# A change to a kernel

A Trainium2 kernel in raw Bass. Each change is traced through the code before it is run; then its result is given, and at the end why.

## The inputs

From the reference program:

~~~python
D_MODEL = 1024
BATCH = 1
SEQ = 256
DEPTH = 1
D_FF = 2816
F_GROUPS = 4
F_GROUP_CH = 128
F_WIDTH = F_GROUPS * F_GROUP_CH
DA_HEADS = 4
DA_HEAD_DIM = 64
DA_V_DIM = 2 * DA_HEAD_DIM
QK_WIDTH = DA_HEADS * 2 * DA_HEAD_DIM
V_WIDTH = DA_HEADS * DA_V_DIM
GATE_WIDTH = 2 * D_MODEL
IN_WIDTH = F_WIDTH + 2 * QK_WIDTH + V_WIDTH + GATE_WIDTH
REL_BUCKETS = 32
REL_MAX_DIST = 128
Q_BLOCK = 128
NORM_EPS = 1e-6
SUBLN_EPS = 1e-5
DEPTH_2 = 2
CHUNK = 64
N_A_LAYERS = DEPTH_2 // 2
N_B_LAYERS = DEPTH_2 - N_A_LAYERS
A_WIDTH = 2 * D_MODEL
A_GROUP_LEN = 128
A_HEAD_CH = 128
A_HEADS = A_WIDTH // A_HEAD_CH
B_HEAD_DIM = 64
B_HEADS = D_MODEL // B_HEAD_DIM
B_WIDTH = B_HEADS * B_HEAD_DIM
B_PREV_CHUNKS = 8
B_BAND = (B_PREV_CHUNKS + 1) * CHUNK
B_LEFT_PAD = B_PREV_CHUNKS * CHUNK
REL_CLIP = 256
N_REL = 2 * REL_CLIP + 1
EPS = 1e-6
NEG_INF = -1e30
_drawn_inputs = setup_inputs
def setup_inputs(seed=0):
    out = dict(first_inputs(seed))
    for name, value in second_inputs(seed + 1).items():
        if name != "x":
            out[name + "_2"] = value
    return out
def setup_inputs(seed=0):
    import zlib
    import numpy as np
    out = dict(_drawn_inputs(seed))
    spreads = {}
    factors = {'ffn1_norm': 4.879,
     'mix_norm': 2.947,
     'lambda_k1': 8.0,
     'lambda_q2': 8.0,
     'subln_g': 7.006,
     'ffn2_norm': 6.946,
     'a_norm_g_2': 3.753,
     'a_ln_g_2': 8.0,
     'a_ln_b_2': 8.0,
     'kv_norm_g_2': 8.0,
     'b_norm_g_2': 8.0,
     'final_norm_g_2': 2.843}
    for name, (base, spread) in spreads.items():
        noise = np.random.default_rng([zlib.crc32(name.encode()), seed]).standard_normal(out[name].shape)
        drawn = base * np.exp(spread * noise) if base else spread * noise
        out[name] = __import__('jax').numpy.asarray(drawn.astype(out[name].dtype))
    for name, factor in factors.items():
        out[name] = (out[name] * factor).astype(out[name].dtype)
    return out
~~~

## The kernel

This version passes the check below. Parts that the changes do not touch are left out, as marked.

~~~python
import itertools
from contextlib import ExitStack
import numpy as np
import concourse.bass as bass
from concourse import mybir
from concourse.alu_op_type import AluOpType as ALU
P = 128
TOK = 256
NT = TOK // P
D = 1024
KD = D // P
BC = 256
# ... lines 13 to 57 left out
WIDE = [("ffn1", k, i) for i in WIDE1 for k in ("gate", "up")] + [("ffn1", "gate", NF - 1)]
WIDE += [("mixin", k, 0) for k in ("q", "k", "uf")] + [("mixin", k, 1) for k in ("q", "k", "uf")]
WIDE += [("gates", k, i) for i in range(4) for k in ("ga", "gb")]
WIDE += [("ffn2", k, i) for i in range(1, NF) for k in ("gate", "up")]
WIDE += [("gmlp", k, i) for i in range(0, 7) for k in ("z", "u")] + [("gmlp", "z", 7)]
# ... lines 63 to 69 stand in the diff
RS_COL |= {(what, t): (c + t, 1) for t in range(NT) for what, c in (("first", 104), ("pair", 106))}
# ... lines 71 to 82 stand in the diff
    "x_in10": "x of token tile 1 loaded, its first half", "x_in11": "its second half",
    "first0": "first half of weight block 0 loaded", "first1": "first half of weight block 1 loaded",
    "xf0": "x^T of token tile 0 times the first gain, first half", "xf1": "its second half",
    "xf2": "that of token tile 1, first half", "xf3": "its second half",
    "gc_ps": "first gain by features in a bank", "gc": "and in SBUF", "rb": "powers of the first norm along columns",
    "hi_first": "hi part of the first half of block 1",
    "const_in": "lambda vectors, subln gain and DFT matrices loaded",
    "gain0": "norm gains loaded into GAIN[0]", "gain1": "norm gains loaded into GAIN[1]",
    "ident": "identity (2 steps)", "half": "the exponent -1/2",
    "pair0": "pairs of blocks multiplied for token tile 0", "pair_silu": "first gate of the second layer, tile 0",
# ... lines 93 to 112 left out
    "lam": "VectorE's steps of lambda", "lam_act": "exponentials of lambda",
    "m_q": "Q -> SBUF", "m_v": "V -> SBUF", "m_uf": "Fourier input -> SBUF",
    "m_s": "score banks", "m_add": "bias added", "m_max": "row maxima", "m_neg": "negated maxima",
    "m_exp": "exponentials", "m_rcp": "1 / row sums", "m_c2": "lambda / row sum", "m_t2": "second softmax scaled",
    "m_attn": "attention rows", "m_pT_ps": "attention transposed", "m_pT": "and in SBUF", "m_pv": "attention * V",
    "m_on": "o -> SBUF", "m_sq": "o squared", "m_ssq": "sums of o squared", "m_onn": "o normalised (4 a step)",
    "m_oT": "o transposed", "m_oT_hi": "its hi part", "m_oT_lo": "its lo part",
    "m_t1_ps": "half of the channel DFT", "m_t1a": "token tile 0 of all of it in SBUF (3)", "m_t1b": "token tile 1 (3)",
    "m_ft_ps": "half of the token DFT, cosine and sine part", "m_ft_cos": "all of the cosine part in SBUF (2)",
# ... lines 122 to 127 stand in the diff
    "a_mix": "tokens mixed", "a_zu": "b_s added",
    "b_hb": "relative bias loaded", "b_mask": "chunk mask in it", "b_k": "K -> SBUF", "b_q": "Q -> SBUF",
    "b_v": "V -> SBUF", "b_s": "score banks (4 an iteration)", "b_add": "bias added (3)", "b_max": "row maxima (2)",
    "b_neg": "negated maxima (2)", "b_exp": "exponentials (8)", "b_rcp": "1 / row sums", "b_p": "rows times them (2)",
    "b_pT_ps": "probabilities transposed (3)", "b_pTa": "banks G, U of them in SBUF (2)", "b_pTb": "bank R",
    "b_pv": "(probabilities * V)^T", "b_sz": "silu(z)",
}
def build(nc, T, out):
# ... lines 136 to 138 left out
    with ctx:
# ... lines 140 to 149 left out
        RAW = [sb(f"raw{s}", KD * BC) for s in range(NRAW)]
        HI_ALL, LO_ALL = sb("hi", NHL * KD * BC, f32r), sb("lo", NHL * KD * BC, f32r)
        HI, LO = ([a[:, s * KD * BC:(s + 1) * KD * BC] for s in range(NHL)] for a in (HI_ALL, LO_ALL))
        X = sb("residual", NT * D)
        XN = sb("xn", NT * D)
        xn1 = cursor[0] - 4 * D
        HH_LAST, HL_LAST = at("h_hi_last", 512, f32r, xn1), at("h_lo_last", 512, f32r, xn1 + 2 * KB)
        XT_ALL = sb("xT", 2 * KD * TOK, f32r)
        XT = [XT_ALL[:, c * KD * TOK:(c + 1) * KD * TOK] for c in range(2)]
        GAIN = [sb("gain0", D), sb("gain1", D)]
# ... lines 160 to 163 left out
        IDENT = sb("ident", P)
        ST = sb("stats", 112)
        HALF = sb("minus_half", 4)
        r0 = region(16 * KB)
        XK_ALL = at("xTk", 2 * KD * TOK, f32r, r0)
        XK = [XK_ALL[:, c * KD * TOK:(c + 1) * KD * TOK] for c in range(2)]
# ... lines 170 to 198 left out
        HB = at("bias2", HEADS2 * TOK, f32, a0)
        PTB = at("probsT", 4 * 3 * P, f32, a0 + 16 * KB)
        V2 = [at(f"v2_{b}", 512, f32, a0 + (22 + 2 * b if b < 3 else 36) * KB) for b in range(4)]
        HH2 = [at(f"h_hi_c{b}", 512, f32r, a0 + (28 + 2 * b) * KB) for b in range(2)]
        HL2 = [at(f"h_lo_c{b}", 512, f32r, a0 + (32 + 2 * b) * KB) for b in range(2)]
# ... lines 204 to 210 stand in the diff
        def v3(ap, a):
            return ap.rearrange("p (a c) -> p a c", a=a)
        def fbc(ap, n):
            return ap.unsqueeze(2).broadcast_to([ap.shape[0], ap.shape[1], n])
        def cols_of(w, j):
# ... lines 216 to 218 left out
        w_in, a_in, w_kv, w_qz = T["w_in"][0], T["a_w_in_2"][0], T["w_kv_2"], T["b_w_qz_2"][0]
        COLS = {("ffn1", "gate"): (T["ffn1_wg"][0], 0), ("ffn1", "up"): (T["ffn1_wu"][0], 0),
# ... lines 221 to 228 left out
        def load_block(sp, n):
# ... lines 230 to 235 left out
            if kind == "yab":
                dst = v3(RAW[s][:, :], KD)
                sp.dma_start(dst[:, 0:4, :], cols_of(T["w_fourier_out"][0], i)).then_inc(full[s], 16)
                sp.dma_start(dst[:, 4:8, :], cols_of(T["w_attn_out"][0], i)).then_inc(full[s], 16)
            elif (ph, kind) in ROWS:
                dst = RAW[s][:, :].rearrange("p (r c) -> p r c", r=2)
                sp.dma_start(dst, rows_of(ROWS[ph, kind], i)).then_inc(full[s], 16)
# ... lines 243 to 245 left out
        def load_half(sp, n, half):
            w, j = COLS[BLOCKS[n][:2]]
            rows = slice(4 * half, 4 * half + 4)
            sp.dma_start(v3(RAW[n][:, :], KD)[:, rows, :], cols_of(w, j + BLOCKS[n][2])[:, rows, :]).then_inc(
# ... lines 250 to 264 left out
        def hi(act, n):
            if n < NB:
                act.wait_ge(full[n % NRAW], LANDED[n])
                if n >= NHL:
                    act.wait_ge(S["used"], n - NHL + 1)
                act.activation(HI[n % NHL][:, :], RAW[n % NRAW][:, :], ACT.Copy).then_inc(S["hi"], 1)
        def lo(dve, n):
            if n < NB:
                dve.wait_ge(S["hi"], n + 1)
                dve.tensor_tensor(LO[n % NHL][:, :], RAW[n % NRAW][:, :], HI[n % NHL][:, :].bitcast(f32),
                                  ALU.subtract).then_inc(S["lo"], 1)
# ... lines 276 to 280 left out
        def lo_half(dve, n, half):
# ... lines 282 to 284 left out
            op = dve.tensor_tensor(LO[n % NHL][:, c], RAW[n % NRAW][:, c], HI[n % NHL][:, c].bitcast(f32), ALU.subtract)
            if half:
                op.then_inc(S["lo"], 1)
        def load_x(engine, t, c):
            engine.dma_start(X[:, t * D + c * 512:t * D + (c + 1) * 512],
                             T["x"][0, t * P:(t + 1) * P, c * 512:(c + 1) * 512]).then_inc(S[f"x_in{t}{c}"], 16)
        def load_gain_first(engine):
            engine.dma_start(G8, T[GAINS[0]][0].rearrange("(k p) -> k p", p=P)).then_inc(S["gain0"], 16)
# ... lines 293 to 299 stand in the diff
            wh, wl = v3(HI[n % NHL][:, :], KD), v3(LO[n % NHL][:, :], KD)
            for f in range(2):
                o = (other if f and other else bank)[:, f * TOK:(f + 1) * TOK]
                if f and other_free:
                    pe.wait_ge(*other_free)
                for k in range(nk):
                    if half_way and f == 0 and k == nk // 2:
                        pe.wait_ge(S["xt_lo"], half_way)
# ... lines 308 to 315 left out
        def wide_to_features(pe, b, banks, free, x=None):
# ... lines 317 to 331 left out
            of_lo(banks[0], slice(0, P), False).then_inc(S["wide"], 1)
            pe.wait_ge(*free[1])
            of_lo(banks[1], slice(P, 2 * P), True)
            of_hi(banks[1], slice(P, 2 * P), False).then_inc(S["used"], 1)
        def summed(b, f):
            return S["wide_sum"], 2 * NTHW[b] + f + 1
        def to_tokens(pe, n, bank, x, tiles=range(NT), half_way=0, ks=range(KD)):
            wh, wl = v3(HI[n % NHL][:, :], KD), v3(LO[n % NHL][:, :], KD)
            for t in tiles:
                o = bank[:, t * BC:(t + 1) * BC]
                for k in ks:
                    if half_way and k == KD // 2:
                        pe.wait_ge(S["xt_lo"], half_way)
# ... lines 345 to 349 left out
        def pair_to_tokens(pe, n, bank, x, t, half_way=0, ks=range(KD)):
# ... lines 351 to 353 left out
            for k in ks:
                if half_way and k == KD // 2:
                    pe.wait_ge(S["xt_lo"], half_way)
# ... lines 357 to 395 left out
        def contract_last(pe, ph, q=None):
            a, b = COUNT[ph] - 2, COUNT[ph] - 1
            contract_ready(pe, ph, a)
            contract_part(pe, ph, a, 0)
            contract_ready(pe, ph, b)
            contract_part(pe, ph, b, 0, (0,)).then_inc(S["acc_end"], 1)
            contract_part(pe, ph, b, 0, (1,)).then_inc(S["acc_end"], 1)
            contract_part(pe, ph, a, 1).then_inc(S["used"], 1)
            contract_part(pe, ph, b, 1, (0,)).then_inc(S["acc_end"], 1)
            if q is not None:
# ... lines 406 to 412 stand in the diff
                b = 2 * t + half
                pe.wait_ge(S["xn"], rows_done(g, t, half))
                for k in range(4):
                    c = t * D + (4 * half + k) * P
                    end = pe.transpose(xt_bank(q, b)[:, k * P:(k + 1) * P], XN[:, c:c + P], IDENT[:, :])
                end.then_inc(S["xt_ps"], 1)
        def busy(pe, n):
            for _ in range(n):
                pe.matmul(ACC[2][:, 0:P], IDENT[:, :], IDENT[:, :], start=True, stop=True)
# ... lines 422 to 426 left out
        def x_transposes(pe, t, half):
# ... lines 428 to 432 left out
            end.then_inc(S["xt_ps"], 1)
        def power_row(pe, t):
            c = RS_COL["norm", 0, t][0]
            pe.wait_ge(S["rsqrt"], RS_ORDER.index(("norm", 0, t)) + 1)
            pe.transpose(RB[t], ST[:, c:c + 1].broadcast_to([P, P]), IDENT[:, :]).then_inc(S["rb"], 1)
        def pe_start(pe):
# ... lines 439 to 441 left out
            pe.transpose(ACC[1][:, 0:KD], G8, IDENT[0:KD, 0:KD]).then_inc(S["gc_ps"], 1)
# ... lines 443 to 462 left out
            pe.wait_ge(S["xt_lo"], 3)
            to_tokens(pe, 1, U, XT, (1,), half_way=4).then_inc(S["used"], 1)
# ... lines 465 to 476 left out
        def pe_ffn(pe, ph, q, after=None):
            for i in range(NF):
# ... lines 479 to 486 left out
                if i == 0:
                    pe.wait_ge(S["silu"], H0[ph])
                    pe.wait_ge(S["xt_lo"], 4 * q + 1)
# ... lines 490 to 492 left out
                    pair_to_tokens(pe, n, G, XT, 0, ks=range(6, KD)).then_inc(S["pair0"], 1)
                    pe.wait_ge(S["xt_lo"], 4 * q + 3)
                    pair_to_tokens(pe, n, U, XT, 1, half_way=4 * q + 4).then_inc(S["used"], 2)
                else:
                    if ph == "ffn1":
                        if i == NF - 1:
                            wide_to_features(pe, (ph, "gate", i), (G, U), [summed((ph, "up", i - 1), f) for f in range(2)])
                        else:
                            pe.wait_ge(S["silu"], H0[ph] + i)
                            to_features(pe, n, G, XT).then_inc(S["used"], 1)
# ... lines 503 to 519 left out
                    if ph == "ffn1" and i == NF - 1:
                        to_features(pe, n + 1, G, XT, other=U, other_free=summed((ph, "gate", i), 1)).then_inc(S["used"], 1)
                    elif ph == "ffn1":
                        to_features(pe, n + 1, U, XT).then_inc(S["used"], 1)
# ... lines 524 to 606 left out
        def pe_mixin(pe):
            n = NTH["mixin", "v", 0]
            pe.wait_ge(S["lo"], n + 1)
            pe.wait_ge(S["xt_lo"], 4 + 1)
# ... lines 611 to 613 left out
            pair_to_tokens(pe, n, M, XT, 0, ks=range(6, KD)).then_inc(S["pair0"], 1)
            pe.wait_ge(S["xt_lo"], 4 + 3)
            pair_to_tokens(pe, n, ACC[1], XT, 1, half_way=4 + 4).then_inc(S["used"], 2)
# ... lines 617 to 637 left out
        def pe_gates(pe):
            def wide(kind, i, free):
                pe.wait_ge(S["lo"], NTH["gates", kind, i] + 1)
                wide_to_features(pe, ("gates", kind, i), GATE_BANKS[kind, i], free)
            def sums(kind, i):
                return [summed(("gates", kind, i), f) for f in range(2)]
            def branches(i, banks, free, other=None):
# ... lines 645 to 648 left out
                to_features(pe, n, banks[0], FT, 0, 4).then_inc(S["yab_f"], 1)
# ... lines 650 to 652 left out
                if other:
                    to_features(pe, n, banks[1], OT, 4, 4, other=other, first_half="g_half").then_inc(S["used"], 1)
                else:
                    to_features(pe, n, banks[1], OT, 4, 4).then_inc(S["used"], 1)
# ... lines 657 to 682 left out
        def one_to_tokens(pe, n, bank, place, t, ks=range(KD)):
# ... lines 684 to 691 left out
        def pe_gmlp(pe):
            n = NTH["vgate", "v", 0]
            pe.wait_ge(S["lo"], n + 2)
            pe.wait_ge(S["xt_lo"], 12 + 1)
            pair_to_tokens(pe, n, ACC[0], XT, 0, half_way=12 + 2).then_inc(S["pair0"], 1)
            pe.wait_ge(S["lo"], n + 3)
            pe.wait_ge(S["res"], 12)
# ... lines 699 to 702 left out
            pe.wait_ge(S["xt_lo"], 12 + 3)
            pair_to_tokens(pe, n, ACC[2], XT, 1, half_way=12 + 4).then_inc(S["used"], 2)
            pe.wait_ge(S["lo"], n + 4)
            one_to_tokens(pe, n + 3, ACC[1], 1, 0).then_inc(S["pair0"], 1)
            pair_to_tokens(pe, n + 2, ACC[3], XT, 1).then_inc(S["used"], 2)
            for m in (2, 3):
                pe.wait_ge(S["lo"], n + 2 * m + 2)
                pe.wait_ge(S["a_v"], 2 * (m - 2) + 1)
                pair_to_tokens(pe, n + 2 * m, VGB[m % 2][0], XT, 0).then_inc(S["pair0"], 1)
                pe.wait_ge(S["a_v"], 2 * (m - 2) + 2)
                pair_to_tokens(pe, n + 2 * m, VGB[m % 2][1], XT, 1).then_inc(S["used"], 2)
# ... lines 714 to 738 left out
            for i in range(2, 8):
# ... lines 740 to 750 left out
                else:
# ... lines 752 to 755 left out
                    to_features(pe, NTH[u], U, XT, other=G, first_half="u_half").then_inc(S["used"], 1)
            contract_last(pe, "gmlp", 4)
        PT_ORDER = [(U, G, R)] * 4
        WK = ((G, U), (ACC[1], ACC[2]), (ACC[2], ACC[3]), (ACC[0], ACC[1]))
# ... lines 760 to 782 left out
        def b_pT(pe, i):
            for bank in PT_ORDER[i]:
                pe.wait_ge(S["b_p"], 2 * i + 1 + (bank is R))
# ... lines 786 to 808 left out
                                skip_group_check=True)
            end.then_inc(S["b_pv"], 1)
        def pe_chunk(pe):
            n = NTH["chunk", "v", 0]
            pe.wait_ge(S["lo"], n + 1)
            pe.wait_ge(S["xt_lo"], 16 + 1)
            pe.wait_ge(S["lo"], n + 2)
            pair_to_tokens(pe, n, M, XK, 0, half_way=16 + 2, ks=range(0, 6))
            transposes(pe, 4, 1)
# ... lines 818 to 831 stand in the diff
            wide(("chunk", "k", 1), WK[1], ((S["b_v"], 2), summed(("chunk", "q", 0), 0)), XK_ALL)
            wide(("chunk", "q", 1), WQ[1], (summed(("chunk", "q", 0), 1), summed(("chunk", "z", 0), 1)))
            b_pT(pe, 0)
            pe.wait_ge(S["lo"], n + 9)
            pair_to_tokens(pe, n + 7, M, XK, 0).then_inc(S["pair0"], 1)
            pe.wait_ge(*summed(("chunk", "k", 1), 0))
            pair_to_tokens(pe, n + 7, ACC[1], XK, 1).then_inc(S["used"], 2)
# ... lines 839 to 870 left out
        def half_row(t, c):
            return slice(t * D + c * 512, t * D + (c + 1) * 512)
        def square(act, g, t, c):
            act.activation(SA[:, :] if (t, c) == (1, 0) else XN[:, half_row(t, c)], X[:, half_row(t, c)], ACT.Square,
                           scale=D ** -0.5,
                           accum_out=ST[:, 4 * g + 2 * t + c:4 * g + 2 * t + c + 1]).then_inc(S["ssq"], 1)
        def variance(dve, g, t):
            dve.wait_ge(S["ssq"], squares_done(g, t))
            c = RS_COL["norm", g, t][0]
# ... lines 880 to 882 left out
        def power(pool, what):
            c, w = RS_COL[what]
            pool.wait_ge(S["var"], RS_ORDER.index(what) + 1)
            pool.tensor_tensor(ST[:, c:c + w], ST[:, c:c + w], HALF[:, 0:w], ALU.pow).then_inc(S["rsqrt"], 1)
        def power_first(pool, t):
# ... lines 888 to 895 stand in the diff
            for n in range(2):
                dve.scalar_tensor_tensor(out=dst[:, half_row(t, n)], in0=X[:, half_row(t, n)], scalar=ST[:, c:c + 1],
                                         in1=GAIN[g % 2][:, n * 512:(n + 1) * 512], op0=ALU.mult,
                                         op1=ALU.mult).then_inc(S["xn"], 1)
        def add_acc(dve, t, c, scale):
            dve.scalar_tensor_tensor(out=X[:, half_row(t, c)], in0=ACC[2 * t + c][:, :], scalar=scale,
                                     in1=X[:, half_row(t, c)], op0=ALU.mult, op1=ALU.add).then_inc(S["res"], 1)
        def xt_dst(x, b):
            t, half = b // 2, b % 2
            return v3(x[:, :], KD)[:, 4 * half:4 * half + 4, t * P:(t + 1) * P]
        def xt_hi(act, q, x, b):
            act.wait_ge(S["xt_ps"], 4 * q + b + 1)
            act.activation(xt_dst(x[0], b), v3(xt_bank(q, b)[:, :], 4), ACT.Copy).then_inc(S["xt_hi"], 1)
        def xt_lo(dve, q, x, b):
# ... lines 910 to 915 stand in the diff
            dve.wait_ge(S["xt_ps"], b + 1)
            dve.tensor_tensor(xf(b), v3(XBANK[b][:, :], 4), fbc(GC[:, 4 * (b % 2):4 * (b % 2) + 4], P),
                              ALU.mult).then_inc(S[f"xf{b}"], 1)
        def normed(b):
            return v3(XTN[:, b * 512:(b + 1) * 512], 4)
        def norm_first(dve, b):
            dve.wait_ge(S["rb"], b // 2 + 1)
            dve.wait_ge(S[f"xf{b}"], 1)
            dve.tensor_tensor(normed(b), xf(b), RB[b // 2].unsqueeze(1).broadcast_to([P, 4, P]), ALU.mult).then_inc(S["xn"], 1)
        def xt_hi_first(act, b):
            act.wait_ge(S["xn"], b + 1)
            act.activation(xt_dst(XT[0], b), normed(b), ACT.Copy).then_inc(S["xt_hi"], 1)
        def xt_lo_first(dve, b):
            dve.wait_ge(S["xt_hi"], b + 1)
            dve.tensor_tensor(xt_dst(XT[1], b), normed(b), xt_dst(XT[0], b).bitcast(f32), ALU.subtract).then_inc(S["xt_lo"], 1)
        def h_hi(act, ph, i):
# ... lines 932 to 936 left out
            if ph in ("ffn1", "ffn2") and i == 0:
                act.wait_ge(S["hT"], 1 if ph == "ffn1" else 2)
                act.activation(HH[:, :], M[:, :], ACT.Copy).then_inc(S["hh"], 1)
# ... lines 940 to 943 left out
            act.activation(h_parts(ph, i)[0][:, :], H[:, :], ACT.Copy).then_inc(S["hh"], 1)
        LAST = D + 512
        def act_end(act):
            act.wait_ge(S["gain1"], 16 * 4)
            for c, bank in enumerate((G, U)):
                act.activation(bank[:, :], GAIN[1][:, c * 512:(c + 1) * 512], ACT.Copy).then_inc(S["end_gain"], 1)
            for t, c in ((0, 0), (0, 1), (1, 0)):
                act.wait_ge(S["res"], 16 + 2 * t + c + 1)
                square(act, 7, t, c)
            for n, k in enumerate((31, 108)):
                act.wait_ge(S["res"], 19 + n + 1)
                cols = slice(LAST + n * BC, LAST + (n + 1) * BC)
                act.activation(XN[:, cols], X[:, cols], ACT.Square, scale=D ** -0.5,
                               accum_out=ST[:, k:k + 1]).then_inc(S["ssq"], 1)
            k = RS_COL["norm", 7, 1][0]
            act.wait_ge(S["rsqrt"], RS_ORDER.index(("norm", 7, 1)) + 1)
            act.wait_ge(S["end_xg"], 1)
            o = XN[:, half_row(1, 0)]
# ... lines 962 to 969 stand in the diff
                    square(act, g, t, c)
                hi(act, n + 2 + t)
                xt_hi(act, q, x, 2 * t)
                xt_hi(act, q, x, 2 * t + 1)
        def wide_act(act, b, banks, dst, f, scale=1.0):
            if f:
                act.wait_ge(S["used"], NTH[b] + 1)
            else:
                act.wait_ge(S["wide"], NTHW[b] + 1)
            act.activation(dst[:, f * TOK:(f + 1) * TOK], banks[f][:, TOK:512], ACT.Copy,
                           scale=scale).then_inc(S["wide_r"], 1)
        def act_ffn2(act):
# ... lines 982 to 998 left out
            for half, (h, count, hh) in enumerate((("f_h", 1, "f_hh"), ("h", H0["ffn2"] + NF, "hh"))):
                c = slice(half * TOK, (half + 1) * TOK)
                act.wait_ge(S[h], count)
                act.activation(HH_LAST[:, c], H[:, c], ACT.Copy).then_inc(S[hh], 1)
# ... lines 1003 to 1020 left out
        def act_ffn(act, ph):
            for i in range(NF if ph == "ffn1" else 1):
# ... lines 1023 to 1043 left out
                else:
# ... lines 1045 to 1047 left out
                    else:
                        for t in range(NT):
                            c = slice(t * BC, (t + 1) * BC)
                            k = RS_COL["norm", 0, t][0]
                            act.activation(SA[:, c], G[:, c], ACT.Silu, scale=ST[:, k:k + 1]).then_inc(S[("silu_first", "silu")[t]], 1)
# ... lines 1053 to 1074 left out
        def t1_act(act, n):
            act.wait_ge(S["m_t1_ps"], n)
            for bank, dst, sem in ((M, SA, "m_t1a"), (R, SB, "m_t1b")):
                half = bank[:, 0:4 * NCH].rearrange("p (g c k) -> p g c k", g=2, c=2)
                full = dst[:, :].rearrange("p (g c k) -> p g c k", g=2, c=2)
                act.activation(full[:, :, :, 0:NCH], half, ACT.Copy).then_inc(S[sem], 1)
                for c, sign in enumerate((1.0, -1.0)):
                    act.activation(full[:, :, c, NCH:P], half[:, :, c, 63:0:-1], ACT.Copy, scale=sign).then_inc(S[sem], 1)
        def m_pT_act(act, j):
# ... lines 1084 to 1086 left out
            act.activation(PT1[0][:, :], ACC[0][:, :], ACT.Copy).then_inc(S["m_pT"], 1)
            act.wait_ge(S["m_pT_ps"], 2 * j + 2)
            act.activation(PT1[1][:, :], ACC[1][:, :], ACT.Copy).then_inc(S["m_pT"], 1)
# ... lines 1090 to 1093 left out
        def ft_cos_act(act, j):
# ... lines 1095 to 1099 left out
            act.activation(y[:, :, 0:NCOS], cos, ACT.Copy).then_inc(S["m_ft_cos"], 1)
            act.activation(y[:, :, NCOS:TOK], cos_back, ACT.Copy).then_inc(S["m_ft_cos"], 1)
        def ft_hi_act(act, j):
            act.wait_ge(S["m_ft"], 2 * j + 2)
            act.activation(FT[0][:, 2 * j * TOK:2 * (j + 1) * TOK], FTS[:, :], ACT.Copy).then_inc(S["m_ft_hi"], 1)
        def oT_act(act, j):
            act.wait_ge(S["m_oT"], j + 1)
            act.activation(OT[0][:, 2 * j * TOK:2 * (j + 1) * TOK], OTB[j][:, :], ACT.Copy).then_inc(S["m_oT_hi"], 1)
        def m_v_act(act, t):
# ... lines 1109 to 1112 left out
            act.activation(V1[t][:, :], (M, ACC[1])[t][:, :], ACT.Copy).then_inc(S["m_v"], 1)
# ... lines 1114 to 1148 left out
        def act_gates(act):
# ... lines 1150 to 1199 left out
            for half, (h, hh) in enumerate((("g_h", "g_hh"), ("h", "hh"))):
                c = slice(half * TOK, (half + 1) * TOK)
                act.wait_ge(S[h], H0["gates"] + 4 if half else 1)
                act.activation(HH_LAST[:, c], H[:, c], ACT.Copy).then_inc(S[hh], 1)
# ... lines 1204 to 1209 left out
        def act_pair(act, n):
# ... lines 1211 to 1216 left out
            def square_x(m, t, c):
                act.wait_ge(S["res"], 8 + 2 * t + c + 1)
# ... lines 1219 to 1235 left out
        def act_gmlp(act):
# ... lines 1237 to 1296 left out
            act.activation(HH_LAST[:, 0:TOK], H[:, 0:TOK], ACT.Copy).then_inc(S["last_hh"], 1)
# ... lines 1298 to 1300 left out
            act.activation(HH_LAST[:, TOK:512], H[:, TOK:512], ACT.Copy).then_inc(S["hh"], 1)
        def act_chunk(act):
            n = NTH["chunk", "v", 0]
            def v(i):
# ... lines 1305 to 1308 left out
                act.activation(V2[i][:, :], (M, ACC[1])[i % 2][:, :], ACT.Copy).then_inc(S["b_v"], 1)
# ... lines 1310 to 1337 left out
            def p_t(i):
                if i:
                    act.wait_ge(S["b_pv"], i)
                for bank in PT_ORDER[i]:
                    if bank is not R:
                        two = slice(2, 4) if bank is U else slice(0, 2)
                        act.wait_ge(S["b_pT_ps"], pt_count(i, bank))
                        act.activation(v3(PTB[:, :], 4)[:, two, P:3 * P], v3(bank[:, :], 2),
                                       ACT.Copy).then_inc(S["b_pTa"], 1)
# ... lines 1347 to 1354 stand in the diff
            wide_q(0)
            hi(act, n + 7)
            wide_z(0)
            warm(act, ACT.Exp)
            hi(act, n + 8)
# ... lines 1360 to 1402 left out
            p_t(3)
            h_hi(act, "chunk", 3)
        def h_lo(dve, ph, i):
            dve.wait_ge(S["hh"], H0[ph] + i + 1)
            a, b = h_parts(ph, i)
# ... lines 1408 to 1431 stand in the diff
        def dve_end(dve):
            for c in range(2):
                dve.wait_ge(S["acc_end"], 12 + c + 1)
                add_acc(dve, 0, c, 1.0)
            variance(dve, 7, 0)
            k = RS_COL["norm", 7, 0][0]
            dve.wait_ge(S["rsqrt"], RS_ORDER.index(("norm", 7, 0)) + 1)
            for c in range(2):
                dve.wait_ge(S["end_gain"], c + 1)
                dve.scalar_tensor_tensor(out=XN[:, half_row(0, c)], in0=(G, U)[c][:, :], scalar=ST[:, k:k + 1],
                                         in1=X[:, half_row(0, c)], op0=ALU.mult, op1=ALU.mult).then_inc(S["xn"], 1)
# ... lines 1443 to 1447 left out
            dve.wait_ge(S["res"], 16 + 4)
            o = X[:, LAST + BC:LAST + 2 * BC]
            dve.scalar_tensor_tensor(out=o, in0=R[:, 0:BC], scalar=1.0, in1=o, op0=ALU.mult, op1=ALU.add).then_inc(S["res"], 1)
# ... lines 1451 to 1456 left out
            dve.wait_ge(S["rsqrt"], RS_ORDER.index(("norm", 7, 1)) + 1)
            dve.wait_ge(S["end_gain"], 2)
            for q in range(2):
                cols = slice(LAST + q * BC, LAST + (q + 1) * BC)
                dve.scalar_tensor_tensor(out=XN[:, cols], in0=U[:, q * BC:(q + 1) * BC], scalar=ST[:, k:k + 1],
                                         in1=X[:, cols], op0=ALU.mult, op1=ALU.mult).then_inc(S["end_q"], 1)
        def bias_prepare(dve):
# ... lines 1464 to 1487 left out
            dve.tensor_tensor(v3(rises[:, 0:n * h4], n), v3(low[:, 0:n * h4], n)[:, ::-1, :],
                              v3(low[:, h4:], n)[:, ::-1, :], ALU.subtract).then_inc(S["bias_rel"], 1)
            dve.tensor_tensor(rises[:, n * h4:(n + 1) * h4], RBI[:, 17 * h4:18 * h4], RBI[:, 0:h4],
                              ALU.subtract).then_inc(S["bias_rel"], 1)
            dve.tensor_tensor(rises[:, (n + 1) * h4:NSTEP * h4], RBI[:, 18 * h4:32 * h4], RBI[:, 17 * h4:31 * h4],
                              ALU.subtract).then_inc(S["bias_rel"], 1)
# ... lines 1494 to 1508 left out
        def bias_sign(act, s):
# ... lines 1510 to 1518 left out
            if s == 0:
                act.activation(B1_OF[:, :, 3, :], v3(SGN[0][:, :], NT), ACT.Identity, bias=BASE[:, 3:4],
                               scale=rise).then_inc(S["bias_prod"], 1)
            else:
                if s > 2:
                    act.wait_ge(S["bias_acc"], s - 2)
                act.activation(PROD[s % 2], SGN[s % 4][:, :], ACT.Copy, scale=rise).then_inc(S["bias_prod"], 1)
        def bias_out(act):
            act.wait_ge(S["bias_dve"], 3 * NSTEP)
            for h, bank in enumerate((M, R)):
                act.activation(B1_OF[:, :, h, :], v3(bank[:, :], NT), ACT.Copy).then_inc(S["bias_out"], 1)
# ... lines 1530 to 1547 left out
        def lambda_dve(dve):
# ... lines 1549 to 1557 left out
            dve.tensor_tensor(ST[:, LAM + 4:LAM + 5], ST[:, LAM + 3:LAM + 4], ST[:, LAM + 2:LAM + 3],
                              ALU.subtract).then_inc(S["lam"], 1)
# ... lines 1560 to 1563 left out
        def wide_dve(dve, b, banks, dst, f):
            dve.wait_ge(S["wide_r"], 2 * NTHW[b] + f + 1)
            o = dst[:, f * TOK:(f + 1) * TOK]
            dve.tensor_tensor(o, banks[f][:, 0:TOK], o, ALU.add).then_inc(S["wide_sum"], 1)
# ... lines 1568 to 1572 left out
        def dve_ffn2(dve):
            def h_last(up):
# ... lines 1575 to 1583 left out
                dve.tensor_tensor(HL_LAST[:, first], H[:, first], HH_LAST[:, first].bitcast(f32),
                                  ALU.subtract).then_inc(S["f_hl"], 1)
                dve.wait_ge(S["hh"], H0["ffn2"] + NF)
                dve.tensor_tensor(HL_LAST[:, second], H[:, second], HH_LAST[:, second].bitcast(f32),
                                  ALU.subtract).then_inc(S["hl"], 1)
# ... lines 1589 to 1781 left out
        def dve_gates(dve):
# ... lines 1783 to 1794 left out
            def gated_last():
# ... lines 1796 to 1814 left out
                dve.tensor_tensor(HL_LAST[:, second], H[:, second], HH_LAST[:, second].bitcast(f32),
                                  ALU.subtract).then_inc(S["hl"], 1)
            def wide(kind, i, dst):
                for f in range(2):
                    wide_dve(dve, ("gates", kind, i), GATE_BANKS[kind, i], dst, f)
# ... lines 1820 to 1852 left out
        def dve_pair(dve, n):
            def times_gain(t, c):
                dve.wait_ge(S["res"], 8 + 2 * t + c + 1)
                dve.wait_ge(S["gain1"], 16 * 2)
                dve.tensor_tensor(XN[:, half_row(t, c)], X[:, half_row(t, c)], GAIN[1][:, c * 512:(c + 1) * 512],
                                  ALU.mult).then_inc(S["a_xg"], 1)
            def variances(t):
# ... lines 1860 to 1863 left out
                dve.wait_ge(S["var"], RS_ORDER.index(("first", t)) + 1)
# ... lines 1865 to 1870 left out
            def both_norms(t):
                dve.wait_ge(S["rsqrt"], RS_ORDER.index(("pair", t)) + 1)
                dve.wait_ge(S["gain0"], 16 * 3)
                for c in range(2):
                    o = XN[:, half_row(t, c)]
                    dve.scalar_tensor_tensor(out=o, in0=o, scalar=ST[:, 106 + t:107 + t],
                                             in1=GAIN[0][:, c * 512:(c + 1) * 512], op0=ALU.mult,
                                             op1=ALU.mult).then_inc(S["xn"], 1)
# ... lines 1879 to 1905 left out
            for t in range(NT):
                dve.wait_ge(S["rsqrt"], RS_ORDER.index(("first", t)) + 1)
                for c in range(2):
                    o = X[:, half_row(t, c)]
                    dve.scalar_tensor_tensor(out=o, in0=o, scalar=ST[:, 104 + t:105 + t],
                                             in1=GAIN[1][:, c * 512:(c + 1) * 512], op0=ALU.mult,
                                             op1=ALU.mult).then_inc(S["xn"], 1)
        def dve_gmlp(dve):
# ... lines 1914 to 1918 left out
            def v_ln(i):
# ... lines 1920 to 1927 left out
                if i == 0:
                    dve.wait_ge(S["rsqrt"], RS_ORDER.index(("ln",)) + 1)
# ... lines 1930 to 1949 left out
            def gated_last():
# ... lines 1951 to 1955 left out
                dve.tensor_tensor(HL_LAST[:, 0:TOK], H[:, 0:TOK], HH_LAST[:, 0:TOK].bitcast(f32),
                                  ALU.subtract).then_inc(S["last_hl"], 1)
# ... lines 1958 to 1960 left out
                dve.tensor_tensor(HL_LAST[:, TOK:512], H[:, TOK:512], HH_LAST[:, TOK:512].bitcast(f32),
                                  ALU.subtract).then_inc(S["hl"], 1)
# ... lines 1963 to 2023 left out
        def b_softmax(dve, i):
# ... lines 2025 to 2032 left out
            dve.tensor_reduce(ST[:, 80:84], v3(XN[:, 0:D], 4), AX.X, ALU.max).then_inc(S["b_max"], 1)
# ... lines 2034 to 2039 left out
            dve.tensor_reduce(ST[:, 84:88], v3(XN[:, D:1536], 4), AX.X, ALU.max).then_inc(S["b_max"], 1)
# ... lines 2041 to 2053 left out
        def b_h(dve, i):
            dve.wait_ge(S["b_pv"], i + 1)
            dve.wait_ge(S["b_sz"], i + 1)
            dve.wait_ge(S["hl"], H0["chunk"] + i)
            dve.tensor_tensor(H[:, :], M[:, :], SA[:, :], ALU.mult).then_inc(S["h"], 1)
# ... lines 2059 to 2070 stand in the diff
            def k(i):
                for f in range(2):
                    wide_dve(dve, ("chunk", "k", i), WK[i], KT2, f)
            def q(i):
                for f in range(2):
# ... lines 2076 to 2134 left out
        def load_ln_params(pool, i):
            pool.dma_start(APAR[i % 2][:, :], T["a_par"][i, :].partition_broadcast(P)).then_inc(S[f"a_par{i % 2}"], 16)
        def load_w_s(pool):
            pool.wait_ge(S["lo"], NTH["ffn2", "gate", 2] + 1)
            pool.dma_start(WT[:, :], T["a_ws_t"]).then_inc(S["a_ws"], 16)
# ... lines 2140 to 2142 left out
        def store(engine, t, c):
            rows_out = out[0].rearrange("(t p) (n c) -> t n p c", p=P, n=2)
            engine.dma_start(rows_out[t, c], XN[:, half_row(t, c)]).then_inc(S["out_done"], 16)
        def store_quarter(engine, q):
            rows_out = out[0].rearrange("(t p) (n c) -> t n p c", p=P, n=4)
            engine.dma_start(rows_out[1, 2 + q], XN[:, LAST + q * BC:LAST + (q + 1) * BC]).then_inc(S["out_done"], 16)
        block = ctx.enter_context(nc.Block())
        @block.sync
        def _(sp):
# ... lines 2152 to 2168 left out
            for n in range(LEAD + 1, NB):
                b = BLOCKS[n - LEAD]
                if b == ("ffn1", "gate", 3):
                    load_gain(sp, 1)
                    for m, name in enumerate(("lambda_q1", "lambda_k1", "lambda_q2", "lambda_k2")):
                        sp.dma_start(LQ[:, m * DH:(m + 1) * DH], T[name][0].partition_broadcast(P)).then_inc(S["const_in"], 16)
                    sp.dma_start(SUBG[:, :], T["subln_g"][0].partition_broadcast(P)).then_inc(S["const_in"], 16)
                    sp.dma_start(CC[:, :], T["dft_ch"]).then_inc(S["const_in"], 16)
                    sp.dma_start(v3(CS[:, :], NT), T["dft_tok"]).then_inc(S["const_in"], 16)
                elif b == ("gates", "ga", 0):
                    load_gain(sp, 2)
                elif b == ("ffn2", "gate", 0):
                    load_gain(sp, 3)
# ... lines 2182 to 2189 stand in the diff
            store(sp, 0, 0)
            sp.wait_ge(S["xn"], rows_done(7, 0, 1))
            store(sp, 0, 1)
            for q in range(2):
                sp.wait_ge(S["end_q"], q + 1)
# ... lines 2195 to 2197 left out
        def _(pool):
            pool.memset(IDENT[:, :], 0.0).then_inc(S["ident"], 1)
# ... lines 2200 to 2213 left out
            pool.wait_ge(S["res"], 12)
# ... lines 2215 to 2222 left out
            pool.wait_ge(S["res"], 16)
# ... lines 2224 to 2226 left out
            pool.wait_ge(S["res"], 16 + 3)
            pool.wait_ge(S["gain1"], 16 * 4)
            pool.tensor_tensor(XN[:, half_row(1, 0)], X[:, half_row(1, 0)], GAIN[1][:, 0:512], ALU.mult).then_inc(S["end_xg"], 1)
# ... lines 2230 to 2300 left out
def kernel(**inputs):
    import concourse.bacc as bacc
    from concourse.bass_utils import run_bass_kernel_spmd
    arrays = {name: np.ascontiguousarray(a) for name, a in inputs.items()}
    ch, tk = np.arange(P), np.arange(TOK)
    ang_c = 2 * np.pi * (np.outer(ch, ch) % P) / P
    ang_t = 2 * np.pi * (np.outer(tk, tk) % TOK) / TOK
    cos, sin = np.cos(ang_c)[:, :NCH], np.sin(ang_c)[:, :NCH]
    arrays["dft_ch"] = (np.concatenate([cos, sin], 1) / np.sqrt(P * TOK)).astype(np.float32)
    dft = np.concatenate([np.cos(ang_t)[:, :NCOS], -np.sin(ang_t)[:, 1:NSIN + 1]], 1).reshape(NT, P, TOK)
    arrays["dft_tok"] = np.ascontiguousarray(dft.transpose(1, 0, 2)).astype(np.float32)
    arrays["steps"] = 0.5 - np.array(STEPS, np.float32)
# ... lines 2313 to 2318 stand in the diff
    out = nc.dram_tensor("out", (1, TOK, D), mybir.dt.float32, kind="ExternalOutput").ap()
    build(nc, T, out)
    r = run_bass_kernel_spmd(nc, [{"in_" + name: a for name, a in arrays.items()}], core_ids=[0])
    return r.results[0]["out"]
~~~

## The check

Each version is built for the chip and then run in the instruction-level simulator with its race detector on. The run must end, and the outputs must be finite and agree with the reference within bounds. A version can fail by a data race, a semaphore race, a deadlock, NaN or inf, wrong values, a read of memory that it has not written, or a refusal by the build. The simulator fills memory that was never written with NaN and refuses most reads of bytes that still belong to an earlier tile.

## Change 1, to the kernel above

~~~diff
--- before.py
+++ after.py
@@ -63,7 +63,7 @@
 WIDE += [b for b in BLOCKS if b[0] == "chunk" and b[1] in ("k", "q", "z")]
 NTHW = {b: n for n, b in enumerate(WIDE)}
 UNITS = [(0, 0), (0, 1), (1, 0), (1, 1), (2, 0), (2, 1), (4, 0), (4, 1), (3, 0), (3, 1),
-         (5, 0), (5, 1), (6, 0), (6, 1), (7, 0), (7, 1)]
+         (5, 0), (5, 1), (7, 0), (7, 1)]
 RS_COL = {("norm", g, t): (32 + 2 * g + t, 1) for g in (0, 1) for t in range(NT)}
 RS_COL |= {("head", 0): (74, 4), ("head", 1): (74, 4)}
 RS_COL |= {("norm", 2, t): (36 + t, 1) for t in range(NT)}
@@ -71,12 +71,12 @@
 RS_COL |= {("ln",): (72, 2)}
 RS_COL |= {("norm", g, t): (32 + 2 * g + t, 1) for g in (5, 7) for t in range(NT)}
 RS_ORDER = list(RS_COL)
-GAINS = ["ffn1_norm", "mix_norm", "ffn2_norm", "final_norm", "a_norm_g_2", "kv_norm_g_2", "b_norm_g_2",
-         "final_norm_g_2"]
+GAINS = ["ffn1_norm", "mix_norm", "ffn2_norm", "final_norm", "a_norm_g_2", None, None, "final_norm_g_2"]
+XK_ORDER = [(norm, b) for norm in range(2) for b in range(4)]
 def rows_done(g, t, half=1):
     return 2 * UNITS.index((g, t)) + half + 1
 def squares_done(g, t):
-    return 2 * [u for u in UNITS if u[0] != 6].index((g, t)) + 2
+    return 2 * UNITS.index((g, t)) + 2
 SEMS = {
     "hi": "hi parts of weight blocks", "lo": "lo parts of weight blocks", "used": "weight blocks multiplied",
     "x_in00": "x of token tile 0 loaded, its first half", "x_in01": "its second half",
@@ -122,6 +122,7 @@
     "m_ft": "sine part added (2)", "m_ft_hi": "hi part of the DFT", "m_ft_lo": "its lo part",
     "a_xg": "half rows of X times the final norm's gain", "a_pair": "steps of the two norms' variances",
     "a_v": "v after gelu", "a_bn": "its statistics by 256", "a_mv": "its mean and variance (a token tile each)",
+    "xk_hi": "hi parts of x^T times both vectors of the chunked attention (4 of 128 tokens a bank, 2 x 4 banks)",
     "a_mu": "its negated mean",
     "a_par0": "LayerNorm parameters loaded, even blocks", "a_par1": "odd blocks", "a_ws": "W_s^T of all heads loaded",
     "a_zero": "its masked part", "a_vg": "(v - mean) * gain (2 tiles)", "a_vs": "v after LayerNorm (2 tiles)",
@@ -204,7 +205,7 @@
         KT2, QT2 = SB, GAIN[0][:, 0:512]
         G, U, M, R = [ctx.enter_context(nc.psum_tensor(n, [P, 512], f32)) for n in ("pG", "pU", "pM", "pR")]
         ACC = [ctx.enter_context(nc.psum_tensor(f"pAcc{i}", [P, 512], f32)) for i in range(4)]
-        XBANK, XBANK_M, XBANK_B = (G, U, M, R), (G, U, R, ACC[0]), (ACC[2], ACC[3], R, ACC[0])
+        XBANK, XBANK_M = (G, U, M, R), (G, U, R, ACC[0])
         RB = (ACC[0][:, 0:P], ACC[3][:, 0:P])
         S = {n: ctx.enter_context(nc.semaphore("s_" + n)) for n in SEMS}
         full = [ctx.enter_context(nc.semaphore(f"s_full{s}")) for s in range(NRAW)]
@@ -293,7 +294,9 @@
         def load_gain(sp, n):
             w = T[GAINS[n]]
             w = w if len(w.shape) == 1 else w[0]
-            if n > 1:
+            if n == 7:
+                sp.wait_ge(S["xt_lo"], 24)
+            elif n > 1:
                 sp.wait_ge(S["xn"], rows_done(n - 2, 1))
             sp.dma_start(GAIN[n % 2][:, :], w.partition_broadcast(P)).then_inc(S[f"gain{n % 2}"], 16)
         def to_features(pe, n, bank, x, k0=0, nk=KD, half_way=0, other=None, first_half=None, other_free=None):
@@ -406,7 +409,7 @@
                 transposes(pe, q, 0)
             contract_part(pe, ph, b, 1, (1,)).then_inc(S["used"], 1)
         def xt_bank(q, b):
-            return (XBANK_B if q == 5 else XBANK_M if q in (1, 4) else XBANK)[b]
+            return (XBANK_M if q in (1, 4) else XBANK)[b]
         def transposes(pe, q, t):
             g = q if q < 3 else q + 1
             for half in range(2):
@@ -818,14 +821,12 @@
             pair_to_tokens(pe, n, M, XK, 0, ks=range(6, KD)).then_inc(S["pair0"], 1)
             pe.wait_ge(S["xt_lo"], 16 + 3)
             pair_to_tokens(pe, n, ACC[1], XK, 1, half_way=16 + 4).then_inc(S["used"], 2)
-            transposes(pe, 5, 0)
-            transposes(pe, 5, 1)
             def wide(b, banks, free, x=None):
                 pe.wait_ge(S["lo"], NTH[b] + 1)
                 wide_to_features(pe, b, banks, free, x)
             def sums(kind, i):
                 return [summed(("chunk", kind, i), f) for f in range(2)]
-            wide(("chunk", "k", 0), WK[0], [(S["xt_lo"], 16 + 4)] * 2, XK_ALL)
+            wide(("chunk", "k", 0), WK[0], [(S["xt_lo"], 20 + f + 1) for f in range(2)], XK_ALL)
             wide(("chunk", "q", 0), WQ[0], [(S["xt_lo"], 24)] * 2)
             wide(("chunk", "z", 0), WZ[0], ((S["b_v"], 1), (S["xt_lo"], 24)))
             b_scores(pe, 0)
@@ -888,8 +889,8 @@
             pool.wait_ge(S["var"], RS_ORDER.index(("first", t)) + 1)
             pool.tensor_tensor(ST[:, 104 + t:105 + t], ST[:, 38 + 2 * t:39 + 2 * t], HALF[:, 0:1],
                                ALU.pow).then_inc(S["rsqrt"], 1)
-        def rows(dve, g, t, dst, rstd_of=None):
-            what = ("norm", g if rstd_of is None else rstd_of, t)
+        def rows(dve, g, t, dst):
+            what = ("norm", g, t)
             c = RS_COL[what][0]
             dve.wait_ge(S["rsqrt"], RS_ORDER.index(what) + 1)
             dve.wait_ge(S[f"gain{g % 2}"], 16 * (g // 2 + 1))
@@ -910,6 +911,32 @@
             dve.wait_ge(S["xt_hi"], 4 * q + b + 1)
             dve.tensor_tensor(xt_dst(x[1], b), v3(xt_bank(q, b)[:, :], 4), xt_dst(x[0], b).bitcast(f32),
                               ALU.subtract).then_inc(S["xt_lo"], 1)
+        CG = GAIN[1][:, 0:2 * KD]
+        def gain_of(norm, b, k):
+            c = KD * norm + 4 * (b % 2) + k
+            return CG[:, c:c + 1]
+        def xk_hi(act, norm, x, b):
+            act.wait_ge(S["xt_ps"], 16 + b + 1)
+            act.wait_ge(S["gain1"], 16 * 3)
+            for k in range(4):
+                act.activation(xt_dst(x[0], b)[:, k, :], xt_bank(4, b)[:, k * P:(k + 1) * P], ACT.Copy,
+                               scale=gain_of(norm, b, k)).then_inc(S["xk_hi"], 1)
+        def xk_lo(dve, norm, b):
+            x = XT if norm else XK
+            place = XK_ORDER.index((norm, b))
+            for k in range(4):
+                dve.wait_ge(S["xk_hi"], 4 * place + k + 1)
+                end = dve.scalar_tensor_tensor(out=xt_dst(x[1], b)[:, k, :], in0=xt_bank(4, b)[:, k * P:(k + 1) * P],
+                                               scalar=gain_of(norm, b, k), in1=xt_dst(x[0], b)[:, k, :].bitcast(f32),
+                                               op0=ALU.mult, op1=ALU.subtract)
+            end.then_inc(S["xt_lo"], 1)
+        def rows_plain(dve, g, t):
+            what = ("norm", g, t)
+            c = RS_COL[what][0]
+            dve.wait_ge(S["rsqrt"], RS_ORDER.index(what) + 1)
+            for n in range(2):
+                dve.tensor_scalar(XN[:, half_row(t, n)], X[:, half_row(t, n)], ST[:, c:c + 1], None,
+                                  ALU.mult).then_inc(S["xn"], 1)
         def xf(b):
             return v3(XTF[:, b * 512:(b + 1) * 512], 4)
         def xt_first(dve, b):
@@ -962,8 +989,25 @@
             act.activation(o, o, ACT.Copy, scale=ST[:, k:k + 1]).then_inc(S["end_row"], 1)
             act.wait_ge(S["end_row"], 1)
             store(act, 1, 0)
+        def act_turn_twice(act, r, g, n):
+            for t in range(NT):
+                for c in range(2):
+                    act.wait_ge(S["res"], 4 * r + 2 * t + c + 1)
+                    square(act, g, t, c)
+                if t:
+                    hi(act, n + 2)
+                xk_hi(act, 0, XK, 2 * t)
+                xk_hi(act, 0, XK, 2 * t + 1)
+            xk_hi(act, 1, XT, 0)
+            xk_hi(act, 1, XT, 1)
+            hi(act, n + 3)
+            xk_hi(act, 1, XT, 2)
+            xk_hi(act, 1, XT, 3)
         def act_turn(act, r, g, q, x, n):
             hi(act, n + 1)
+            if q == 4:
+                act_turn_twice(act, r, g, n)
+                return
             for t in range(NT):
                 for c in range(2):
                     act.wait_ge(S["res"], 4 * r + 2 * t + c + 1)
@@ -1347,8 +1391,6 @@
             v(0)
             hi(act, n + 4)
             v(1)
-            for b in range(4):
-                xt_hi(act, 5, XT, b)
             hi(act, n + 5)
             wide_k(0)
             hi(act, n + 6)
@@ -1408,24 +1450,34 @@
             src = M if ph in ("ffn1", "ffn2") and i == 0 else H
             dve.tensor_tensor(b[:, :], src[:, :], a[:, :].bitcast(f32), ALU.subtract).then_inc(S["hl"], 1)
         def dve_turn(dve, r, g, q, ph, scale, x, n):
+            def x_rows(t):
+                if q == 4:
+                    rows_plain(dve, g, t)
+                else:
+                    rows(dve, g, t, XN)
+            def x_lo(b):
+                if q == 4:
+                    xk_lo(dve, 0, b)
+                else:
+                    xt_lo(dve, q, x, b)
             lo_half(dve, n + 1, 0)
             for c in range(2):
                 dve.wait_ge(S["acc_end"], 3 * r + c + 1)
                 add_acc(dve, 0, c, scale)
             lo_half(dve, n + 1, 1)
             variance(dve, g, 0)
-            rows(dve, g, 0, XN)
+            x_rows(0)
             dve.wait_ge(S["acc_end"], 3 * r + 3)
             add_acc(dve, 1, 0, scale)
-            xt_lo(dve, q, x, 0)
-            xt_lo(dve, q, x, 1)
+            x_lo(0)
+            x_lo(1)
             dve.wait_ge(S["used"], NTH[ph, CONTRACT[ph], COUNT[ph] - 1] + 1)
             add_acc(dve, 1, 1, scale)
             variance(dve, g, 1)
-            rows(dve, g, 1, XN)
+            x_rows(1)
             lo_half(dve, n + 2, 0)
-            xt_lo(dve, q, x, 2)
-            xt_lo(dve, q, x, 3)
+            x_lo(2)
+            x_lo(3)
             lo_half(dve, n + 2, 1)
             if r < 3:
                 lo(dve, n + 3)
@@ -2059,12 +2111,11 @@
         def dve_chunk(dve):
             n = NTH["chunk", "v", 0]
             dve_turn(dve, 3, 5, 4, "gmlp", 1.0, XK, n)
-            for t in range(NT):
-                dve.wait_ge(S["xt_ps"], 16 + 2 * t + 2)
-                rows(dve, 6, t, XN, rstd_of=5)
+            xk_lo(dve, 1, 0)
+            xk_lo(dve, 1, 1)
             lo(dve, n + 3)
-            for b in range(4):
-                xt_lo(dve, 5, XT, b)
+            xk_lo(dve, 1, 2)
+            xk_lo(dve, 1, 3)
             lo(dve, n + 4)
             dve.wait_ge(S["b_hb"], 16)
             dve.memset(v3(HB[:, :], HEADS2)[0:CHUNK, :, 0:CHUNK], NEG).then_inc(S["b_mask"], 1)
@@ -2182,8 +2233,8 @@
                 elif b == ("ffn2", "gate", 1):
                     load_gain(sp, 4)
                 elif b == ("gmlp", "z", 0):
-                    load_gain(sp, 5)
-                    load_gain(sp, 6)
+                    sp.wait_ge(S["xn"], rows_done(3, 1))
+                    sp.dma_start(CG, T["chunk_gains"]).then_inc(S["gain1"], 16)
                 load_block(sp, n)
             load_gain(sp, 7)
             sp.wait_ge(S["xn"], rows_done(7, 0, 0))
@@ -2313,6 +2364,8 @@
     parts = [arrays.pop(name).reshape(AW // BC, BC) for name in ("a_ln_g_2", "a_ln_b_2", "a_b_s_2")]
     arrays["a_par"] = np.concatenate(parts, axis=1)
     arrays["a_ws_t"] = np.ascontiguousarray(arrays.pop("a_w_s_2")[0].transpose(2, 0, 1)).reshape(P, HEADS2 * P)
+    gains = [arrays.pop(name).reshape(KD, P) for name in ("kv_norm_g_2", "b_norm_g_2")]
+    arrays["chunk_gains"] = np.ascontiguousarray(np.concatenate(gains).T)
     nc = bacc.Bacc("TRN2", target_bir_lowering=False, num_devices=1)
     T = {name: nc.dram_tensor("in_" + name, a.shape, mybir.dt.from_np(a.dtype), kind="ExternalInput").ap()
          for name, a in arrays.items()}
~~~

### Trace

1. The hunks in order.
- `UNITS` loses (6,0), (6,1); `squares_done` indexes `UNITS` directly; `GAINS[5]`, `GAINS[6]` become None; `XK_ORDER` is new.
- Semaphore `xk_hi` is new. `XBANK_B` and the q == 5 case of `xt_bank` go.
- `load_gain(7)` waits on `xt_lo` 24.
- `pe_chunk`: `transposes(pe, 5, t)` go; the free waits of `WK[0]` = (G, U) become `xt_lo` 21, 22.
- `rows` loses `rstd_of`.
- New: `CG = GAIN[1][:, 0:16]`, `gain_of`, `xk_hi`, `xk_lo`, `rows_plain`, `act_turn_twice`.
- `act_chunk` loses `xt_hi(act, 5, XT, b)`; `dve_turn` branches on q == 4; `dve_chunk` calls `xk_lo(dve, 1, b)`.
- SP loads `CG` in place of gains 5 and 6; the host builds `chunk_gains`.

2. Counts. `UNITS` has 14 entries; (5,0) is index 10, (7,0) index 12. `rows_done(5,0,0)` = 21, `rows_done(5,1,1)` = 24, `rows_done(7,0,0)` = 25. `rows_plain` increments `xn` twice per tile, giving 21 to 24, and `dve_end` gives 25, 26. `squares_done(7,0)` = 26, as with the old filtered list. `gain1`: gains 1, 3, `CG`, 7 give 64, the `16 * 4` of `act_end`. `gain0` loses gain 6; the printed waits reach only `16 * 3`. `xt_lo`: four increments for norm 0 (17 to 20), four for norm 1 (21 to 24). `xt_ps` now ends at 20 and `xt_hi` at 16; no printed wait asks for more.

3. Values. `chunk_gains` is (16,128) transposed to [128,16]; column `8*norm + 4*(b%2) + k` holds the gain of feature chunk `4*half + k`, partition p. For b = 3, k = 2, norm 1 the column is 14, chunk 6 of `b_norm_g_2`, and the transpose in bank 3 slot 2 reads columns `D + 6*P`. They agree. The scale is an fp32 [128,1] SBUF pointer; `scalar_tensor_tensor` has one PSUM tensor input, all from partition 0, which the Trainium skill, "PSUM — Partial Sum Buffer", allows.

4. `CG`. The DMA waits `xn` >= `rows_done(3,1)` = 20, the last `dve_pair` reader of `GAIN[1]`, the wait that `load_gain(5)` had. `xk_hi` waits `gain1` 48; `xk_lo` waits `xk_hi`, which follows it. Gain 7 overwrites after `xt_lo` 24, whose `stt` waited for `xk_hi` 32, the last ACT reader. Closed on both sides.

5. Banks for q = 4: b0 = G, b1 = U, b2 = R, b3 = `ACC[0]`. The old code held ACT and DVE apart per bank: `xt_lo` waited for `xt_hi`, one activation over the whole bank, before touching it. Does the new split keep that?
ACT, `xk_hi(act, 0, XK, 0)`: four activations read G columns 0:128, 128:256, 256:384, 384:512, each raising `xk_hi` (1, 2, 3, 4).
DVE, `xk_lo(dve, 0, 0)`: `dve.wait_ge(S["xk_hi"], 4 * place + k + 1)` with place 0.
- k = 0 waits for 1, then reads G[:, 0:128] on 128 partitions.
- The ACT instructions for k = 1, 2, 3 have no wait on DVE; only `xt_ps` 17 and `gain1` 48 stand before them.
- k = 1 waits for 2; ACT k = 2, 3 are unordered with it. k = 2 waits for 3; ACT k = 3 is unordered. Only k = 3 follows every ACT read of that call.
So a VectorE read and a ScalarE read of bank G, same quadrants, have no order either way. The Trainium skill, "PSUM — Partial Sum Buffer", states that any two engines on one bank × quadrant collide, reads against reads and disjoint columns included, and that guards go by bank, not by address.

6. Is the overlap hidden by DVE arriving late? Before `x_lo(0)` DVE does `x_rows(0)`, waits `acc_end` 12 and runs `add_acc(dve, 1, 0)`. PE raises that `acc_end` before `transposes(pe, q, 0)`, so DVE can sit at the `xk_hi` 1 wait while PE transposes and ACT starts. Nothing in that chain passes through `xk_hi` 4. The same pattern repeats for places 1 to 7; for place 7, `ACC[0]`, k = 0 waits for 29 while ACT has 30 to 32 to run.

7. A second pairing across the norms. After `xk_hi(act, 0, XK, 3)`, ACT rereads G and U for norm 1 with no wait on `xt_lo`. `square(act, g, 1, 1)` waits `res` 16, raised by `add_acc(dve, 1, 1)`, issued after `x_lo(0)`, `x_lo(1)` on the FIFO queue, so G and U are covered. R and `ACC[0]`: `xk_hi(act, 1, XT, 2)` waits only `xt_ps` 19 and `gain1` 48; `hi(act, n + 3)` before it waits `full` and `used` >= n + 3 - NHL + 1. With NHL of 4 or more that is at most n, the last gMLP block, already met before DVE's `x_lo(2)`; NHL is left out. On the printed lines, DVE's norm-0 reads of R and `ACC[0]` are unordered with ACT's norm-1 reads of the same bytes.

8. Writes into `XT`. ACT overwrites `XT[0]` after `res` 16, which follows the `used` count of the last gMLP contraction, so PE's gMLP reads are over. PE's readers, q and z, wait `xt_lo` 24. That holds.

9. Waits lost with the removed blocks. `transposes(pe, 5, ·)` waited `xn` for group 6, which sat behind `xt_ps` 18, 20 and guarded `XN`; `XN` is no longer rewritten there, and `b_softmax` writes it after `xt_lo` chains that follow `xt_ps` 20. G is rewritten by the k block after `xt_lo` 21, which follows `xk_hi` 20, ACT's last read of G; U after 22, behind `xk_hi` 24. R and `ACC[0]` are reused after 24; `WQ`, `WZ` are left out. `ACC[1]` is written after `xt_lo` 19, as before.

10. Cycles. PE waits `xt_lo` 21, 22; DVE needs `xk_hi` 24; ACT reaches it before `hi(n + 3)`, needing `hi(n + 2)`, `xt_ps` 20. `hi(n + 2)` moves behind tile 1's squares, needing `res` 16; DVE raises it before `lo_half(dve, n + 2, 0)`. PE waits `lo` n + 2, block n + 1, given early in `dve_turn`, before `transposes(pe, 4, 1)`. SP's `xt_lo` 24 wait comes after all blocks are issued. No cycle appears.

11. Weighing. Counts, values, `CG` and the waits close. The build has nothing new to refuse on the printed lines, apart from the Copy with pointer scale into f32r, whose two halves both occur in the passing kernel. The fault of steps 5 and 6 is a missing order in the code on every schedule, first met at bank G in `xk_lo(dve, 0, 0)`; step 7 comes later and is possible. The forecast is a PSUM bank conflict between ScalarE and VectorE reported as a data race; a pass follows only if the detector lets unordered reads of one bank through.

Verdict before the run: it fails with a data race (chance of passing: 30 in 100).

### Result

The version failed with a data race.

~~~text
PsumBankConflict: PSUM bank conflict (core 0): DVE READ(pG) and the earlier Activation READ(pG) both use PSUM bank 0, partitions 0-31, and nothing orders them: the earlier instruction is Activation instruction #517 and engine DVE is only synchronized with Activation instructions through #514.
Prior Instruction I-1882 : ACT Activation out=[dt.float32r@xTk_71_set+768:[[4096, 128], [1, 128]]] in=[dt.float32@pG_set+384:[[512, 128], [1, 128]], 0, dt.float32@gain1_61_set+3:[[1024, 128], [1, 1]], 0] func=ActivationFunctionType.Copy  update:S[s_xk_hi]++1
Current Instruction I-3527 : DVE TensorScalarPtr wait:S[s_xk_hi]>=1 out=[dt.float32r@xTk_71_set+2048:[[4096, 128], [1, 128]]] in=[dt.float32@pG_set:[[512, 128], [1, 128]], dt.float32@gain1_61_set:[[1024, 128], [1, 1]], dt.float32@xTk_71_set:[[4096, 128], [1, 128]]] op0=AluOpType.mult reverse0=False op1=AluOpType.subtract reverse1=False apply_transpose=False is_tensor_scalar_addr=False is_scalar_tensor_tensor=True is_tensor_tensor_scan=False negate_second_output=False 
~~~

## Trying a fix

Step 5's fault: DVE waits `s_xk_hi` >= 1, which covers Activation through #514, while #517 reads pG+384. Its wait must cover all four activations of the bank. Step 7's R and `ACC[0]` pairing also needs ACT to wait for norm 0's `xt_lo`.

~~~diff
--- before.py
+++ after.py
@@ -919,4 +919,6 @@
             act.wait_ge(S["xt_ps"], 16 + b + 1)
             act.wait_ge(S["gain1"], 16 * 3)
+            if norm:
+                act.wait_ge(S["xt_lo"], 16 + b + 1)
             for k in range(4):
                 act.activation(xt_dst(x[0], b)[:, k, :], xt_bank(4, b)[:, k * P:(k + 1) * P], ACT.Copy,
@@ -925,6 +927,6 @@
             x = XT if norm else XK
             place = XK_ORDER.index((norm, b))
+            dve.wait_ge(S["xk_hi"], 4 * place + 4)
             for k in range(4):
-                dve.wait_ge(S["xk_hi"], 4 * place + k + 1)
                 end = dve.scalar_tensor_tensor(out=xt_dst(x[1], b)[:, k, :], in0=xt_bank(4, b)[:, k * P:(k + 1) * P],
                                                scalar=gain_of(norm, b, k), in1=xt_dst(x[0], b)[:, k, :].bitcast(f32),
~~~

DVE now enters each bank after `xk_hi` 4, 8, up to 32, and ACT re-enters it for norm 1 after `xt_lo` 17 to 20, so both directions are ordered. No cycle appears: DVE needs only `xk_hi` 16 for `xt_lo` 20, and ACT reaches 16 before its first new wait. No count changes. The risk is a fault in left-out lines, such as a reader of `XN`, `GAIN[1]` or a reused bank that leaned on removed waits. Chance of passing: 85 in 100.

The patched version passed the check.

The pass confirms that the two hunks together leave no unordered access the detector reports; it was not run on a chip, and neither hunk was tested alone. The patch cures the fault, giving up ACT and DVE overlap within one bank. "also needs" is too firm: step 7 rests on the left-out NHL. For G and U, `res` 16 already gave the new order.

## Why change 1 failed

The deciding rule is in the Trainium skill, "PSUM — Partial Sum Buffer": two engines on one bank × quadrant collide, read against read and at disjoint columns too. On a chip, where the streams overlap, that page gives status 1004 and mostly wrong read data (not run).

In the passing kernel one `xt_hi` activation read the whole bank before `xt_lo` started.

The trace in hindsight. Step 5 decided it, naming bank G, the k = 0 wait for 1 and the unordered ACT reads; step 6 showed that no other chain passes through `xk_hi` 4. Step 7 rested on the left-out NHL, step 9 on the left-out `WQ`, `WZ` and `b_softmax` lines. The pairing that step 7 shows as possible was not reported in the failing run; the patched version closes it, as its norm-1 `xk_hi` waits `xt_lo` 19 for R and 20 for `ACC[0]`. Two doubts of step 11 are settled: the detector reports unordered reads of one bank, and the build accepts the Copy with pointer scale into f32r.

To carry over. When a whole-bank PSUM read is split into pieces with a semaphore increment per piece, check that every access of another engine to the same bank and quadrant is ordered before or after each piece, even where both only read disjoint columns. A wait for the last piece before the other engine's first access is one way to do it. Check the same for a second pass over the bank against the other engine's earlier reads.
